# A change to a kernel

A Trainium2 kernel in raw Bass. Each change is traced through the code before it is run; then its result is given, and at the end why.

## The inputs

From the reference program:

~~~python
D_MODEL = 1024
BATCH = 1
SEQ = 256
DEPTH = 1
HEAD_DIM = 64
MIX_WIDTH = D_MODEL
A_WIDTH = D_MODEL // 4
A_HEADS = A_WIDTH // HEAD_DIM
A_DK = HEAD_DIM
A_DV = HEAD_DIM
B_WIDTH = D_MODEL // 2
B_BLOCKS = B_WIDTH // HEAD_DIM
B_CONV = 4
LRU_C = 8.0
C_WIDTH = MIX_WIDTH - A_WIDTH - B_WIDTH
C_HEADS = C_WIDTH // HEAD_DIM
C_DV = HEAD_DIM
C_DK = C_DV // 2
C_GATE_RANK = 16
C_GATE_NORM = 16.0
CHUNK = 64
D_FF = 2688
FFN_CONV = 3
EPS = 1e-6
F_FLOOR = 1e-20
IN_SIZES = (A_HEADS * A_DK, A_HEADS * A_DK, A_HEADS * A_DV, A_HEADS * A_DV,
            B_WIDTH, B_WIDTH,
            C_HEADS * C_DK, C_HEADS * C_DK, C_WIDTH, C_WIDTH, C_GATE_RANK)
IN_SPLITS = tuple(int(s) for s in np.cumsum(IN_SIZES)[:-1])
IN_COLS = int(sum(IN_SIZES))
DEPTH_2 = 2
BLK = 128
GRID_W = 64
WIN_HEADS = 4
WIN_KV_HEADS = 2
WINDOW = 128
MLA_HEADS = 4
MLA_Q_RANK = 256
MLA_KV_RANK = 128
MLA_NOPE = 64
MLA_ROPE = 32
MLA_V = 64
AX_HEADS = 4
AX_KV_HEADS = 2
DIFF_HEADS = 4
DIFF_QK = 32
def setup_inputs(seed=0):
    out = dict(first_inputs(seed))
    for name, value in second_inputs(seed + 1).items():
        if name != "x":
            out[name + "_2"] = value
    return out
def setup_inputs(seed=0):
    import zlib
    import numpy as np
    out = dict(_drawn_inputs(seed))
    spreads = {}
    factors = {'hgrn_norm': 3.765,
     'rg_b_a': 8.0,
     'rg_b_x': 4.866,
     'gla_b_gate': 4.128,
     'gla_norm': 3.719,
     'win_sink_2': 8.0,
     'mla_q_norm_2': 8.0,
     'mla_kv_norm_2': 8.0,
     'ax_q_norm_2': 8.0,
     'ax_k_norm_2': 8.0,
     'diff_subln_2': 8.0}
    for name, (base, spread) in spreads.items():
        noise = np.random.default_rng([zlib.crc32(name.encode()), seed]).standard_normal(out[name].shape)
        drawn = base * np.exp(spread * noise) if base else spread * noise
        out[name] = jnp.asarray(drawn.astype(out[name].dtype))
    for name, factor in factors.items():
        out[name] = (out[name] * factor).astype(out[name].dtype)
    return out
~~~

## The kernel

This version passes the check below. Parts that the changes do not touch are left out, as marked.

~~~python
from contextlib import ExitStack
import numpy as np
import concourse.bass as bass
from concourse import mybir
from concourse.alu_op_type import AluOpType as ALU
F32 = mybir.dt.float32
BF16 = mybir.dt.bfloat16
I32 = mybir.dt.int32
F32R = mybir.dt.float32r
ACT = mybir.ActivationFunctionType
X = mybir.AxisListType.X
P = 128
S = 256
M = S // P
D = 1024
KD = D // P
HALF = 512
# ... lines 18 to 25 left out
LEVELS = [1, 2, 4, 8, 16, 32, 64, 128]
LEV_N = len(LEVELS) + 1
# ... lines 28 to 44 left out
WCOLS = 256
# ... lines 46 to 49 left out
PWIN_V, PAX_V, PAX_Q, PAX_K, PKR, PDF_V = 0, 128, 256, 512, 640, 672
BESIDE = [(c, z) for c in range(5, len(IN2_CHUNKS)) for z in range(2)]
FFN_TILES = [FT1] + [FT2] * (2 * LAYERS)
# ... lines 53 to 64 left out
CHUNK_NO = {c: i for i, c in enumerate(CHUNKS)}
# ... lines 66 to 71 left out
UNITS = [(kind, m, pr) for kind in KINDS for m in range(M) for pr in range(4 if kind == "dif" else 2)]
# ... lines 73 to 110 left out
        self.sem, self.n, self.at, self.counted = sem, 0, {}, False
    def one(self, event=None, by=1):
        self.n += by
        self.at[event] = self.n
        return by
# ... lines 116 to 122 left out
def program(nc, A, C, out):
    ctx = ExitStack()
    with ctx:
        def sb(name, shape, dt=F32):
            return ctx.enter_context(nc.sbuf_tensor(name, shape, dt))
        bank = [ctx.enter_context(nc.psum_tensor(f"bank{i}", [P, HALF], F32)) for i in range(8)]
        signals = []
        def signal(name):
            signals.append(Signal(ctx.enter_context(nc.semaphore(name))))
            return signals[-1]
        own_v, own_a, own_p = signal("vector_own"), signal("scalar_own"), signal("pool_own")
# ... lines 134 to 141 left out
        wt_high, wt_low_v, wt_low_p = signal("weights_high"), signal("weights_low_vector"), signal("weights_low_pool")
        dn_high, dn_low = signal("down_high"), signal("down_low")
        t_done, tok_done = signal("feature_product_done"), signal("token_product_done")
# ... lines 145 to 154 left out
        cleared_p, first_cols_turned, first_cols_ok = signal("cleared"), signal("mix_gain_transposed"), signal("mix_gain_copied")
        cols_turned, cols_ok = signal("columns_transposed"), signal("columns_copied")
        t_copied_v, t_copied_a = signal("features_copied_vector"), signal("features_copied_scalar")
        tok_copied_a = signal("tokens_copied_scalar")
        softplus_ok, lb_exp, lb_ok, lb_diff = signal("softplus_done"), signal("bound_exp"), signal("bound_done"), signal("bound_diff")
        forget_sig, key_sig, forget_in = signal("forget_sigmoid"), signal("key_sigmoid"), signal("forget_scaled")
        z_done, z_in, z_log, forget_log, cum_ok = signal("gate_logit_done"), signal("gate_logit_copied"), signal("gate_log"), signal("forget_log"), signal("cumulated")
        dist_in, decay_ok, q_decayed, k_decayed = signal("distance_done"), signal("decay_done"), signal("q_decayed"), signal("k_decayed")
        scored, selected, o_done = signal("scores_done"), signal("scores_selected"), signal("heads_done")
# ... lines 164 to 169 stand in the diff
            "lru_remainder", "lru_root", "lru_gelu", "lru_input", "lru_state", "lru_out", "lru_high"))
        proj_v, proj_a = signal("projection_copied_vector"), signal("projection_copied_scalar")
        axial_var, axial_dev, axial_ok = signal("axial_variance"), signal("axial_deviation"), signal("axial_scales")
        lam_sum, lam_exp, small_ok = signal("lambda_sums"), signal("lambda_exp"), signal("lambda_and_sink_done")
# ... lines 174 to 180 left out
        st_gu = [sb(f"st_gu{i}", [P, KD * WCOLS]) for i in range(2)]
        hi_gu = [sb(f"hi_gu{i}", [P, KD * WCOLS], F32R) for i in range(2)]
        lo_gu = [sb(f"lo_gu{i}", [P, KD * WCOLS], F32R) for i in range(2)]
# ... lines 184 to 189 left out
        hi_out3 = sb("hi_out3", [P, KD * WCOLS], F32R)
        lo_out3 = sb("lo_out3", [P, KD * WCOLS], F32R)
# ... lines 192 to 195 left out
        hi_out2, lo_out2 = over("hi_out2", KD * WCOLS, at_proj), over("lo_out2", KD * WCOLS, at_proj + 4 * KD * WCOLS)
        hi_dn = [over(f"hi_dn{i}", D, (at_down, at_proj)[i // 2] + 4 * D * (i % 2)) for i in range(RING)]
        lo_dn = [over(f"lo_dn{i}", D, (at_down, at_proj)[i // 2] + 4 * (KD * WCOLS + D * (i % 2))) for i in range(RING)]
# ... lines 199 to 204 left out
        zeros = sb("zeros", [P, HALF], BF16)
# ... lines 206 to 216 left out
        gbo = sb("gbo", [P, M, D])
# ... lines 218 to 245 left out
        ig = proj[:, :, 0:D]
        gq, gk, lf = c(3, S), c(3, S), c(3, S)
        cum = c(2, 3, S)
        dd, ee = c(3 * S), c(3 * S)
        qs = c(2, 3, S)
        ks = c(2, 3, S)
# ... lines 252 to 259 left out
        spl, lb, oml, lbt = c(4), c(2), c(2), c(2)
# ... lines 261 to 264 left out
        gbt, ra, xc, gi = g4[:, 0:4, :], g4[:, 4:8, :], b4[:, 0:4, :], b4[:, 4:8, :]
# ... lines 266 to 268 left out
        e3 = ee.rearrange("p (a b) -> p a b", a=3)
        z2, a2, z3 = dd[:, 0:S], dd[:, S:2 * S], dd[:, 2 * S:3 * S]
        def xp(b):
            return xpv[:, b // 2, b % 2, :]
        def col(name, i=0, count=1):
            return par1[:, PAR_AT[name] + i:PAR_AT[name] + i + count]
# ... lines 275 to 294 left out
        SCALE_A, SCALE_B, SCALE_C, SCALE_D = HD ** -0.5, (NOPE + ROPE) ** -0.5, HD ** -0.5, 32 ** -0.5
# ... lines 296 to 312 left out
        def copied_views(b, l, c, m):
            dst, src = proj[:, m, TOKENS2[c]:TOKENS2[c] + width_of(CHUNK_NO["in2", l, c])], b[:, 0:width_of(CHUNK_NO["in2", l, c])]
            if c == 0:
                dst = dst.rearrange("p (b a d) -> p b a d", b=2, a=2)
                src = src.rearrange("p (a b d) -> p b a d", a=2, b=2)
            return dst, src
# ... lines 319 to 325 stand in the diff
        def third_place(c):
            return CHUNKS[c][0] != "in2" and CHUNKS[c][2] == 2
        def high_of(c):
# ... lines 329 to 331 left out
        def width_of(c):
# ... lines 333 to 337 left out
            return WCOLS
# ... lines 339 to 342 left out
        def split_view(t_, c):
            return t_[:, :] if width_of(c) == WCOLS else cols_view(t_, c)
        def split_views(tensors, c):
            kind, _, j = CHUNKS[c]
            heads = {2: 2, 6: 4, 7: 4}.get(j) if kind == "in2" else None
# ... lines 348 to 391 left out
        def wait_used(eng, c):
# ... lines 393 to 395 left out
            elif kind == "t" or kind == "in2" and j in FEATURES2:
                eng.wait_ge(t_done.sem, t_done[c, 1 if width_of(c) == WCOLS else 0])
            else:
                eng.wait_ge(tok_done.sem, tok_done[c, 1])
# ... lines 400 to 414 left out
        def wait_summed(eng, i, m, h):
# ... lines 416 to 418 left out
            else:
                eng.wait_ge(tok_done.sem, tok_done[CHUNK_NO[kind, st, 2 * h + 1], m])
        def sync_program(sp):
# ... lines 422 to 491 left out
            sp.wait_ge(cleared_p.sem, cleared_p["gates"])
# ... lines 493 to 503 left out
            sp.wait_ge(lru_state.sem, lru_state[3])
# ... lines 505 to 533 left out
        def pool_program(pool):
            def weights_low(c):
                pool.wait_ge(wt_high.sem, wt_high[c])
                for staged, high, low in split_views([st_gu[c % 2], high_of(c), low_of(c)], c):
                    i = pool.tensor_tensor(low, staged, high.bitcast(F32), ALU.subtract)
                i.then_inc(wt_low_p.sem, wt_low_p.one(c))
            for g in range(2):
                pool.memset(wab[g], 0.0).then_inc(cleared_p.sem, cleared_p.one("gates" if g == 1 else None))
            pool.memset(ones[:, :], 1.0).then_inc(cleared_p.sem, cleared_p.one("ones"))
            pool.memset(zeros[:, :], 0.0).then_inc(cleared_p.sem, cleared_p.one("zeros"))
            pool.memset(xpv, 0.0).then_inc(cleared_p.sem, cleared_p.one("xp"))
            weights_low(0)
# ... lines 546 to 565 stand in the diff
                pool.tensor_tensor(sil[:, m, :], sil[:, m, :], gain_bc, ALU.mult).then_inc(gate_gained.sem, gate_gained.one(m))
            def axial_gains(l, m):
                axh = proj[:, m, PAX_Q:PAX_Q + 384].rearrange("p (h d) -> p h d", d=HD)
                pool.tensor_tensor(axh, axh, bc(hr[:, m, 2:8], 2, HD), ALU.mult).then_inc(own_p.sem, own_p.one())
# ... lines 570 to 572 left out
            def rotate(m, a, b_, cosv, sinv, heads, event=None):
# ... lines 574 to 583 left out
                last = pool.tensor_tensor(b_, b_, t1, ALU.add)
                if event is None:
                    last.then_inc(own_p.sem, own_p.one())
                else:
                    last.then_inc(rotated.sem, rotated.one(event))
# ... lines 589 to 618 left out
        def tensor_program(pe):
# ... lines 620 to 700 left out
            def gate_up_tokens(f, j, m, event=None, turned=None):
# ... lines 702 to 712 left out
                done = tok_gate_up if m == 0 else up_done
                i.then_inc(done.sem, done.one(g))
            def down(f, j, m):
                g, last = tile_no(f, j), j == FFN_TILES[f] - 1
# ... lines 717 to 759 left out
            pe.wait_ge(cleared_p.sem, cleared_p["zeros"])
# ... lines 761 to 772 left out
            pe.wait_ge(t_copied_a.sem, t_copied_a["q1"])
# ... lines 774 to 780 left out
            i.then_inc(t_done.sem, t_done.one((3, 0)))
            pe.wait_ge(t_copied_a.sem, t_copied_a["lr"])
            pe.wait_ge(gates_loaded.sem, gates_loaded["all"])
            pe.wait_ge(t_copied_a.sem, t_copied_a["f1"])
            pe.matmul(bank[7][:, 0:S], wup[0:LR_RANK, :], lr[0:LR_RANK, :], start=True, stop=True).then_inc(z_done.sem, z_done.one(0))
            def chunk(j):
                c = 4 + j
                if j < 4:
                    for z in range(2):
                        if j == 0:
                            if z == 1:
                                pe.wait_ge(z_in.sem, z_in[0])
                        else:
                            pe.wait_ge(t_copied_a.sem, t_copied_a[c - 1, z])
                        t_block(c, z, 6 + z)
# ... lines 796 to 803 stand in the diff
            def slot_of(b, r, pr):
                return (2 * pr + b, r * P) if b < 2 else (2 + b, pr * P)
            def scores(lev, pr, kt, qt, narrow=(False, True)):
                qq, kk = (gq, gk) if lev == 0 else (qs[:, lev % 2], ks[:, lev % 2])
                for b, r in ((0, 0), (1, 0), (0, 1), (1, 1), (0, 2), (2, 0), (1, 2), (3, 0)):
# ... lines 809 to 811 left out
                    bk, c0 = slot_of(b, r, pr)
                    i = pe.matmul(bank[bk][:, c0:c0 + P], kk[base:base + rws, blk, kt * P:(kt + 1) * P],
                                  qq[base:base + rws, blk, qt * P:(qt + 1) * P], start=True, stop=True)
                if narrow[-1]:
                    i.then_inc(scored.sem, scored.one((lev, pr)))
            def outputs(m, part, vt):
                if part == 1:
                    pe.matmul(bank[6 + m][:, :], zeros[:, 0:P], zeros[:, :], start=True, stop=False, skip_group_check=True)
                for b in range(4):
                    for r, (head, _, _, _) in enumerate(BANK_HEADS[b]):
                        v0 = (head * HD) if head < 4 else 512 + (head - 4) * HD
                        i = pe.matmul(bank[6 + m][:, head * HD:(head + 1) * HD], scoreT[:, part, BANK_SLOT[b] + r, :], ig[:, vt, v0:v0 + HD],
                                      start=(part == 0), stop=(part != 1), skip_group_check=True)
# ... lines 825 to 835 stand in the diff
            chunk(0)
            pe.wait_ge(t_copied_v.sem, t_copied_v["q2"])
            pe.wait_ge(t_copied_a.sem, t_copied_a["k2"])
            pe.wait_ge(forget_in.sem, forget_in[0])
            for lev in range(LEV_N):
                if lev:
                    pe.wait_ge(q_decayed.sem, q_decayed[lev])
                    pe.wait_ge(k_decayed.sem, k_decayed[lev])
                if 0 < lev < LEV_N - 1:
                    pe.wait_ge(selected.sem, selected[lev - 1, 3])
                if lev < LEV_N - 1:
                    scores(lev, 0, 0, 0)
# ... lines 848 to 854 stand in the diff
                    fill(7, 3)
                    pe.wait_ge(selected.sem, selected[lev - 1, 3])
                    scores(lev, 0, 0, 1, (True,))
                    outputs(0, 0, 0)
# ... lines 859 to 867 stand in the diff
                cn = CHUNK_NO["out", 0, j]
                hv, lv = cols_view(high_of(cn), cn), cols_view(low_of(cn), cn)
                ts = slice(m * P, (m + 1) * P)
                wait_low(pe, cn)
                for k in blocks:
                    i = mm3(bank[2 * m + j // 2][:, (j % 2) * WCOLS:(j % 2 + 1) * WCOLS], (xTh[:, k, ts], xTl[:, k, ts]), (hv[:, k, :], lv[:, k, :]),
                            k == 2 and j % 2 == 0, k == KD - 1, skip_group_check=True)
                if blocks[-1] == KD - 1:
                    i.then_inc(tok_done.sem, tok_done.one((cn, m)))
# ... lines 877 to 887 left out
            for m in range(M):
                for j in range(2):
                    out_part(m, j, (0, 1, 6, 7))
                for j in range(2, 4):
                    token_half(CHUNK_NO["out", 0, j], m, bank[2 * m + 1][:, (j % 2) * WCOLS:(j % 2 + 1) * WCOLS])
# ... lines 893 to 905 left out
            def mixers(l):
                i = 3 + 3 * l
                def half(c, z):
# ... lines 909 to 920 left out
                    p.then_inc(t_done.sem, t_done.one((cn, z)))
                def axial_turn(w):
# ... lines 923 to 927 left out
                    for b in range(2 - w):
                        for m in range(M):
                            src = proj[:, m, PAX_Q + b * P:PAX_Q + (b + 1) * P] if w == 0 else proj[:, m, PAX_K:PAX_K + P]
# ... lines 931 to 956 left out
                def latent_turn(w, p0):
# ... lines 958 to 962 left out
                    src = (mq, mkk)[w]
# ... lines 964 to 967 left out
                def logits(u):
# ... lines 969 to 988 left out
                    if biased:
                        for v in (u, u + 1):
                            pr = UNITS[v][2]
# ... lines 992 to 994 left out
                    for z in range(2):
                        for v in (u, u + 1):
                            pr = UNITS[v][2]
# ... lines 998 to 1017 left out
                def weighted(u):
                    kind, m, pr = UNITS[u]
# ... lines 1020 to 1114 left out
        def scalar_program(act):
            def weights_high(c):
                act.wait_ge(wt_loaded[c % 2].sem, wt_loaded[c % 2][c])
                used = before_in_ring(c)
                if used is not None and used >= 0:
                    wait_used(act, used)
                for staged, high in split_views([st_gu[c % 2], high_of(c)], c):
                    i = act.activation(high, staged, ACT.Copy)
                i.then_inc(wt_high.sem, wt_high.one(c))
# ... lines 1124 to 1182 left out
            def first_downs(f):
                if f % 2 == 0:
                    last = CHUNK_NO["out" if f == 0 else "out2", 0 if f == 0 else (f - 2) // 2, 3]
                    act.wait_ge(tok_done.sem, tok_done[last, 1])
                for j in range(2):
                    down_weights_high(tile_no(f, j))
            def ffn(f):
# ... lines 1190 to 1192 left out
                for m in range(M):
                    for g in range(tile_no(f, 0), tile_no(f, by_tokens)):
                        done = tok_gate_up if m == 0 else up_done
                        act.wait_ge(done.sem, done[g])
                        act.activation(nonlin[:, g % 2, m * P:(m + 1) * P], bank[(4, 6)[m] + g % 2][:, 0:P], ACT.Silu).then_inc(
                            nonlin_done.sem, nonlin_done.one((g, m)))
                for j in range(by_tokens):
                    g = tile_no(f, j)
                    act.wait_ge(act_turned.sem, act_turned[g])
                    act.activation(actTh[:, g % RING, :], bank[4 + g % 2][:, S:2 * S], ACT.Copy).then_inc(prod_high.sem, prod_high.one(g))
# ... lines 1203 to 1205 left out
                for j in range(by_tokens, tiles):
# ... lines 1207 to 1209 left out
                    act.activation(nonlin[:, t, :], gate[:, S:2 * S], ACT.Copy).then_inc(gate_side.sem, gate_side.one(g))
                    act.wait_ge(gate_summed.sem, gate_summed[g])
                    if f == 0:
                        act.activation(conv[:, t, :], nonlin[:, t, :], ACT.Identity, scale=parc[:, 2, j:j + 1], bias=parc[:, 3, j:j + 1]).then_inc(
# ... lines 1214 to 1219 left out
                    act.activation(act32[:, t, :], up[:, S:2 * S], ACT.Copy).then_inc(up_side.sem, up_side.one(g))
# ... lines 1221 to 1224 left out
                    act.activation(actTh[:, g % RING, :], act32[:, t, :], ACT.Copy).then_inc(prod_high.sem, prod_high.one(g))
# ... lines 1226 to 1236 left out
            act.activation(spl, col("rg_lambda", 0, 4), ACT.Exp, scale=-1.0).then_inc(own_a.sem, own_a.one())
# ... lines 1238 to 1240 left out
            act.activation(spl, spl, ACT.Ln, bias=1.0).then_inc(own_a.sem, own_a.one())
            act.wait_ge(own_a.sem, own_a.n)
            act.activation(spl, spl, ACT.Copy, scale=-8.0).then_inc(softplus_ok.sem, softplus_ok.one(0))
            act.wait_ge(t_done.sem, t_done[0, 1])
            act.activation(gq[:, 1, :], bank[5][:, 0:S], ACT.Copy).then_inc(t_copied_a.sem, t_copied_a.one("q1"))
            weights_high(2)
            act.wait_ge(t_done.sem, t_done[1, 1])
            act.activation(zf[:, 1, :], bank[7][:, 0:S], ACT.Copy).then_inc(t_copied_a.sem, t_copied_a.one("f1"))
            weights_high(3)
            act.wait_ge(t_copied_v.sem, t_copied_v["f0"])
            act.wait_ge(t_copied_a.sem, t_copied_a["f1"])
            act.activation(ee[:, 0:512], zf.rearrange("p a b -> p (a b)"), ACT.Sigmoid).then_inc(forget_sig.sem, forget_sig.one(0))
            act.activation(gk[:, 0:2, :], zf, ACT.Sigmoid, scale=-1.0).then_inc(key_sig.sem, key_sig.one(0))
            act.wait_ge(t_done.sem, t_done[2, 1])
            act.activation(gk[:, 2, :], bank[5][:, 0:S], ACT.Copy).then_inc(t_copied_a.sem, t_copied_a.one("k2"))
            weights_high(4)
            act.wait_ge(t_done.sem, t_done[3, 0])
            act.activation(lr[0:LR_RANK, :], bank[6][0:LR_RANK, 0:S], ACT.Copy).then_inc(t_copied_a.sem, t_copied_a.one("lr"))
            weights_high(5)
# ... lines 1260 to 1263 left out
            act.activation(a2, a2, ACT.Exp, scale=-1.0).then_inc(own_a.sem, own_a.one())
            act.wait_ge(own_a.sem, own_a.n)
            act.activation(a2, a2, ACT.Ln, bias=1.0).then_inc(z_log.sem, z_log.one(0))
            act.activation(lf[:, 0:2, :], lf[:, 0:2, :], ACT.Ln).then_inc(forget_log.sem, forget_log.one(0))
            act.wait_ge(cleared_p.sem, cleared_p["xp"])
            def decays(lev):
                act.wait_ge(dist_in.sem, dist_in[lev])
                act.activation(dd, dd, ACT.Abs).then_inc(own_a.sem, own_a.one())
                act.wait_ge(own_a.sem, own_a.n)
                if lev > 1:
# ... lines 1274 to 1292 stand in the diff
                    act.wait_ge(lru_gated.sem, lru_gated[g, pair])
                    for b in (2 * pair, 2 * pair + 1):
                        i = act.activation(dst[:, b, :], bank[6 + pair][:, (b % 2) * S:(b % 2 + 1) * S], ACT.Sigmoid, bias=col(bias, b))
                    i.then_inc(lru_gate_ok.sem, lru_gate_ok.one((g, pair)))
            def head_squares(m, part, sq):
                act.wait_ge(o_done.sem, o_done[m, part])
                if m == 0:
# ... lines 1300 to 1306 stand in the diff
                    head_squares(0, 0, ee)
# ... lines 1308 to 1315 stand in the diff
                        i = act.activation(aa[:, b, :], ra[:, b, :], ACT.Exp, scale=spl[:, b:b + 1])
# ... lines 1317 to 1339 stand in the diff
            act.activation(xTh[:, 2:6, :], gi, ACT.Copy).then_inc(lru_high.sem, lru_high.one(0))
            head_squares(1, 2, dd)
            act.wait_ge(head_var.sem, head_var[0])
            act.activation(hrs, hsum, ACT.Sqrt).then_inc(head_dev.sem, head_dev.one(0))
            act.wait_ge(gate_gained.sem, gate_gained[1])
            weights_high(CHUNK_NO["out", 0, 2])
            for j, dst in enumerate((0, 1, 6, 7)):
                act.wait_ge(heads_turned.sem, heads_turned[j])
                act.activation(xTh[:, dst, :], bank[4 + j][:, 0:S], ACT.Copy).then_inc(heads_high.sem, heads_high.one(j))
            weights_high(CHUNK_NO["out", 0, 3])
            act.preload_act_table(ACT.Sqrt)
# ... lines 1351 to 1354 left out
            def mixers(l):
                def project(c, z):
                    cn, b = CHUNK_NO["in2", l, c], (bank[(0, 2)[c] + z] if c < 2 else bank[6 + z])
                    done = t_done if c in FEATURES2 else tok_done
                    act.wait_ge(done.sem, done[cn, z])
                    if c not in FEATURES2:
                        dst, src = copied_views(b, l, c, z)
                        p = act.activation(dst, src, ACT.Copy)
                    elif c == 5 or c == 3:
                        at = z if c == 5 else 2
                        act.activation(cT[:, at, :], b[:, 0:S], ACT.Copy, scale=lat_gain[:, at:at + 1])
                        p = act.activation(sqT[:, at, :], b[:, 0:S], ACT.Square)
                    else:
                        dst, scale = {2: (winq, SCALE_A), 6: (difq, SCALE_D), 7: (difk, 1.0)}[c]
                        p = act.activation(dst[:, z, :], b[:, 0:S], ACT.Copy, scale=scale)
                    p.then_inc(proj_a.sem, proj_a.one((l, c, z)))
                def exponentials(u):
                    kind, m, pr = UNITS[u]
# ... lines 1373 to 1376 left out
                    for z in range(2):
                        p = act.activation(pb[:, u % LOGIT_BANKS, z * S:(z + 1) * S], bank[u % LOGIT_BANKS][:, z * S:(z + 1) * S], ACT.Exp,
                                           bias=nm[:, z:z + 1], accum_out=sm[:, z:z + 1])
# ... lines 1380 to 1383 left out
                def probabilities(u):
# ... lines 1385 to 1387 left out
                    act.activation(ptb[:, u % 2, :], bank[3][:, :], ACT.Copy).then_inc(prob_copied.sem, prob_copied.one((l, u)))
# ... lines 1389 to 1392 left out
                act.activation(hr[:, :, 2:8], hr[:, :, 2:8], ACT.Sqrt).then_inc(axial_dev.sem, axial_dev.one(l))
# ... lines 1394 to 1404 left out
                for s in range(units):
                    if s + 1 < units:
                        exponentials(s + 1)
                    if s == 3:
                        act.wait_ge(lat_var.sem, lat_var[l])
                        act.activation(lat, lat, ACT.Sqrt).then_inc(lat_dev.sem, lat_dev.one(l))
# ... lines 1411 to 1413 left out
                    if s in (3, 5):
# ... lines 1415 to 1417 left out
                        act.activation(n[:, m, 0:384], bank[5][:, 0:384], ACT.Copy, scale=lat[:, m, 0:1]).then_inc(
# ... lines 1419 to 1427 left out
                    if s == units - 2:
                        act.wait_ge(sub_var.sem, sub_var[l])
                        act.activation(hq[:, :, 0:4], hq[:, :, 0:4], ACT.Sqrt).then_inc(sub_dev.sem, sub_dev.one(l))
# ... lines 1431 to 1441 left out
        def vector_program(dve):
            def weights_low(c):
                if c in low_by_pool:
                    return
                dve.wait_ge(wt_high.sem, wt_high[c])
                for staged, high, low in split_views([st_gu[c % 2], high_of(c), low_of(c)], c):
                    i = dve.tensor_tensor(low, staged, high.bitcast(F32), ALU.subtract)
                i.then_inc(wt_low_v.sem, wt_low_v.one(c))
# ... lines 1450 to 1453 left out
            def own():
                dve.wait_ge(own_v.sem, own_v.n)
# ... lines 1456 to 1460 left out
            def add(i, m, h):
# ... lines 1462 to 1561 left out
            def ffn(f):
# ... lines 1563 to 1578 left out
                for j in range(by_tokens, tiles):
# ... lines 1580 to 1582 left out
                    dve.tensor_tensor(nonlin[:, t, :], nonlin[:, t, :], gate[:, 0:S], ALU.add).then_inc(gate_summed.sem, gate_summed.one(g))
                    if f == 0:
                        for tap in (1, 0):
# ... lines 1586 to 1591 left out
                            dve.scalar_tensor_tensor(out=cs, in0=nonlin[:, t, 0:S - lag], scalar=parc[:, tap, j:j + 1], in1=cs,
                                                     op0=ALU.mult, op1=ALU.add).then_inc(conv_v.sem, conv_v.one((g, tap)))
                    dve.wait_ge(up_side.sem, up_side[g])
                    dve.tensor_tensor(act32[:, t, :], act32[:, t, :], up[:, 0:S], ALU.add).then_inc(own_v.sem, own_v.one())
# ... lines 1596 to 1618 left out
            dve.reciprocal(lbt, lb).then_inc(own_v.sem, own_v.one())
            own()
            dve.tensor_tensor(lbt, lb, lbt, ALU.mult).then_inc(own_v.sem, own_v.one())
            own()
            dve.tensor_tensor(lb, lbt, lbt, ALU.subtract).then_inc(own_v.sem, own_v.one())
            own()
            dve.tensor_scalar(oml, lb, -1.0, 1.0, ALU.mult, ALU.add).then_inc(lb_ok.sem, lb_ok.one(0))
            dve.wait_ge(t_done.sem, t_done[0, 0])
            dve.tensor_copy(gq[:, 0, :], bank[1][:, 0:S]).then_inc(t_copied_v.sem, t_copied_v.one("q0"))
            weights_low(2)
            dve.wait_ge(t_done.sem, t_done[1, 0])
            dve.tensor_copy(zf[:, 0, :], bank[6][:, 0:S]).then_inc(t_copied_v.sem, t_copied_v.one("f0"))
            weights_low(3)
            dve.wait_ge(t_done.sem, t_done[2, 0])
            dve.tensor_scalar(gq[:, 2, :], bank[4][:, 0:S], 32 ** -0.5, None, ALU.mult).then_inc(t_copied_v.sem, t_copied_v.one("q2"))
# ... lines 1634 to 1636 left out
            for b in range(2):
                dve.tensor_scalar(gk[:, b, :], gk[:, b, :], oml[:, b:b + 1], None, ALU.mult)
                dve.tensor_scalar(lf[:, b, :], ee[:, b * S:(b + 1) * S], oml[:, b:b + 1], lb[:, b:b + 1], ALU.mult, ALU.add).then_inc(
                    own_v.sem, own_v.one())
            own()
            dve.tensor_scalar(lf[:, 0:2, :], lf[:, 0:2, :], F_FLOOR, None, ALU.max).then_inc(forget_in.sem, forget_in.one(0))
            weights_low(4)
            dve.wait_ge(z_done.sem, z_done[0])
            dve.tensor_scalar(z2, bank[7][:, 0:S], col("gla_b_gate"), None, ALU.add).then_inc(z_in.sem, z_in.one(0))
            dve.wait_ge(z_in.sem, z_in[0])
            dve.tensor_scalar(z3, z2, 0.0, 1.0 / 16, ALU.min, ALU.mult).then_inc(own_v.sem, own_v.one())
            weights_low(5)
            dve.wait_ge(z_log.sem, z_log[0])
            own()
            dve.scalar_tensor_tensor(out=lf[:, 2, :], in0=a2, scalar=-1.0 / 16, in1=z3, op0=ALU.mult, op1=ALU.add).then_inc(own_v.sem, own_v.one())
            own()
            dve.wait_ge(forget_log.sem, forget_log[0])
            dve.wait_ge(mask_loaded.sem, mask_loaded["all"])
            for w in range(2):
                k = dve.tensor_tensor_scan(cum[:, w].rearrange("p a b -> p (a b)"), keep[:, w].rearrange("p a b -> p (a b)"),
                                           lf.rearrange("p a b -> p (a b)"), 0.0, ALU.mult, ALU.add)
            k.then_inc(cum_ok.sem, cum_ok.one(0))
            def decays(lev):
                s_ = LEVELS[lev - 1]
                cw = cum[:, 0 if s_ <= CHUNK // 2 else 1].rearrange("p a (n w) -> p (a n) w", w=2 * s_)
                mid = bc(cw[:, :, s_ - 1], 2, 2 * s_)
                if lev == 1:
                    dve.wait_ge(cum_ok.sem, cum_ok[0])
# ... lines 1665 to 1675 stand in the diff
                bk, c0 = (2 * pr + b, 0) if b < 2 else (2 + b, 0 if both else pr * P)
                if both:
                    o = scoreT[:, 0:2, sl, :]
                    p3 = bank[bk][:, 0:2 * P].rearrange("p (a b) -> p a b", a=2)
                    w = 2
                else:
                    o = scoreT[:, dst, sl:sl + w, :]
                    p3 = bank[bk][:, c0:c0 + w * P].rearrange("p (a b) -> p a b", a=w)
                dve.wait_ge(scored.sem, scored[lev, pr if not both else 1])
                if lev:
                    dve.wait_ge(selected.sem, selected[lev - 1, 3])
                if lev == 0:
                    i = dve.tensor_tensor(o, p3, bc(ident[:, :], 1, w), ALU.mult)
                elif dst == 2:
                    i = dve.tensor_copy(o, p3)
                else:
# ... lines 1692 to 1702 stand in the diff
                        k.then_inc(own_v.sem, own_v.one())
                    else:
                        k.then_inc(lru_conv.sem, lru_conv.one(b))
            def head_sums(m, sq):
# ... lines 1707 to 1734 stand in the diff
                        rm = ra[:, 2 * m:2 * m + 2, :]
                        k = dve.scalar_tensor_tensor(out=rm, in0=rm, scalar=1.0, in1=xpv[:, m, :, 0:S], op0=ALU.add, op1=ALU.mult)
# ... lines 1737 to 1749 stand in the diff
            dve.wait_ge(head_dev.sem, head_dev[0])
            dve.reciprocal(hrs, hrs).then_inc(own_v.sem, own_v.one())
            own()
            dve.wait_ge(gate_gained.sem, gate_gained[1])
            for m in range(M):
                o3 = o_tok[:, m, 0:HALF]
                dve.tensor_tensor(o3.rearrange("p (h d) -> p h d", d=HD), bank[6 + m][:, :].rearrange("p (h d) -> p h d", d=HD),
                                  bc(hrs[:, m, :], 2, HD), ALU.mult).then_inc(own_v.sem, own_v.one())
                own()
                dve.tensor_tensor(o3, o3, sil[:, m, :], ALU.mult).then_inc(heads_ok.sem, heads_ok.one(m))
            weights_low(CHUNK_NO["out", 0, 2])
            for j, dst in enumerate((0, 1, 6, 7)):
                dve.wait_ge(heads_high.sem, heads_high[j])
                dve.tensor_tensor(xTl[:, dst, :], bank[4 + j][:, 0:S], xTh[:, dst, :].bitcast(F32), ALU.subtract).then_inc(mix_low.sem, mix_low.one(j))
            weights_low(CHUNK_NO["out", 0, 3])
# ... lines 1765 to 1768 left out
            def mixers(l):
                def project(c, z):
                    cn, b = CHUNK_NO["in2", l, c], (bank[(0, 2)[c] + z] if c < 2 else bank[6 + z])
                    done = t_done if c in FEATURES2 else tok_done
                    dve.wait_ge(done.sem, done[cn, z])
                    if c not in FEATURES2:
                        p = dve.tensor_copy(*copied_views(b, l, c, z))
                    elif c == 3:
                        p = dve.tensor_copy(wink, b[:, 0:S])
                    else:
                        dst, scale = {2: (winq, SCALE_A), 6: (difq, SCALE_D), 7: (difk, 1.0)}[c]
                        p = dve.tensor_scalar(dst[:, z, :], b[:, 0:S], scale, None, ALU.mult)
                    p.then_inc(proj_v.sem, proj_v.one((l, c, z)))
                def axial_squares(m):
                    axh = proj[:, m, PAX_Q:PAX_Q + 384]
                    dve.tensor_tensor(sq2, axh, axh, ALU.mult).then_inc(own_v.sem, own_v.one())
                    own()
                    dve.tensor_reduce(hq[:, m, 2:8], sq2.rearrange("p (h d) -> p h d", d=HD), X, ALU.add).then_inc(own_v.sem, own_v.one())
                    own()
                def lambda_and_sink():
# ... lines 1789 to 1791 left out
                    dve.tensor_tensor(sq, lp[:, 0:4:2, :], lp[:, 1:4:2, :], ALU.mult).then_inc(own_v.sem, own_v.one())
                    own()
                    dve.tensor_reduce(lsum, sq, X, ALU.add).then_inc(lam_sum.sem, lam_sum.one(l))
                    dve.tensor_scalar(nsink, gv["win_sink_2"], -1.0, None, ALU.mult).then_inc(own_v.sem, own_v.one())
                    dve.wait_ge(lam_exp.sem, lam_exp[l])
                    dve.tensor_tensor(lam, lexp[:, 0:1], lexp[:, 1:2], ALU.subtract).then_inc(own_v.sem, own_v.one())
                    own()
                    dve.tensor_tensor(lam, lam, gv["init"][:, 0:1], ALU.add).then_inc(small_ok.sem, small_ok.one(l))
                def maxima(u):
                    kind, m, pr = UNITS[u]
# ... lines 1802 to 1804 left out
                    if kind == "win":
                        p.then_inc(own_v.sem, own_v.one())
# ... lines 1807 to 1809 left out
                def reciprocals(u):
                    kind, m, pr = UNITS[u]
# ... lines 1812 to 1815 left out
                    if kind == "win":
                        dve.tensor_tensor(sm, sm, ex, ALU.add).then_inc(own_v.sem, own_v.one())
                        own()
                    dve.reciprocal(rr, sm).then_inc(own_v.sem, own_v.one())
                    if kind == "dif":
                        own()
                        dve.tensor_scalar(rr[:, 1:2], rr[:, 1:2], lam, None, ALU.mult).then_inc(own_v.sem, own_v.one())
                def outputs(u):
                    kind, m, pr = UNITS[u]
# ... lines 1825 to 1827 left out
                    if kind == "dif":
                        o0 = OUT_COL[kind] + pr * HD
                        dve.tensor_scalar(second, bank[4][:, HD:2 * HD], rr[:, 1:2], None, ALU.mult).then_inc(own_v.sem, own_v.one())
# ... lines 1831 to 1838 left out
                def turned_copy(event, dst, width, scale):
# ... lines 1840 to 1843 left out
                    dve.tensor_scalar(dst, b, scale, None, ALU.mult).then_inc(qk_copied.sem, qk_copied.one(event))
                def latent_variances():
# ... lines 1846 to 1848 left out
                    dve.tensor_scalar(lat[:, :, 1:2], sums[:, :, 1:2], 1.0 / 128, EPS2, ALU.mult, ALU.add).then_inc(lat_var.sem, lat_var.one(l))
# ... lines 1850 to 1973 left out
~~~

## The check

Each version is built for the chip and then run in the instruction-level simulator with its race detector on. The run must end, and the outputs must be finite and agree with the reference within bounds. A version can fail by a data race, a semaphore race, a deadlock, NaN or inf, wrong values, a read of memory that it has not written, or a refusal by the build. The simulator fills memory that was never written with NaN and refuses most reads of bytes that still belong to an earlier tile.

## Change 1, to the kernel above

~~~diff
--- before.py
+++ after.py
@@ -164,6 +164,7 @@
         heads_squared, gate_silu, gate_gained = signal("heads_squared"), signal("gate_silu"), signal("gate_gained")
         head_var, head_dev, heads_ok, heads_turned, heads_high, mix_low = (signal(n) for n in (
             "head_variance", "head_deviation", "heads_normed", "heads_transposed", "heads_high", "mix_low"))
+        lru_tap = signal("rglru_last_tap")
         lru_conv, lru_gated, lru_gate_ok, lru_gx, lru_tanh, lru_square = (signal(n) for n in (
             "lru_conv", "lru_gate_products", "lru_gates", "lru_gated_x", "lru_tanh", "lru_square"))
         lru_rem, lru_root, lru_gelu, lru_u, lru_state, lru_out, lru_high = (signal(n) for n in (
@@ -319,7 +320,7 @@
         def wait_projected(eng, l, c, z):
             s = proj_a if by_scalar(c, z) else proj_v
             eng.wait_ge(s.sem, s[l, c, z])
-        low_by_pool = {CHUNK_NO["t", 0, 0]}
+        low_by_pool = {CHUNK_NO["t", 0, 0], CHUNK_NO["out", 0, 0]}
         def outside_ring(c):
             kind, _, j = CHUNKS[c]
             return kind in ("out", "out2") and j >= 2 or kind == "in2" and j == 2
@@ -546,20 +547,16 @@
             def k_factors(lev):
                 z = lev % 2
                 pool.wait_ge(decay_ok.sem, decay_ok[lev])
+                if lev < LEV_N - 1:
+                    pool.wait_ge(wt_low_v.sem, wt_low_v[lev + 4])
+                else:
+                    pool.wait_ge(lru_rem.sem, lru_rem[0])
                 if lev > 2:
                     pool.wait_ge(scored.sem, scored[lev - 2, 1])
                 pool.tensor_tensor(ks[:, z], gk, e3, ALU.mult).then_inc(k_decayed.sem, k_decayed.one(lev))
-            for lev in range(1, LEV_N):
+            for lev in range(2, LEV_N):
                 k_factors(lev)
-                if lev == 6:
-                    pool.wait_ge(lru_gate_ok.sem, lru_gate_ok[1, 1])
-                    pool.tensor_tensor(gi, gi, xc, ALU.mult).then_inc(lru_gx.sem, lru_gx.one(0))
-            pool.wait_ge(lru_root.sem, lru_root[0])
-            pool.wait_ge(lru_gx.sem, lru_gx[0])
-            pool.tensor_tensor(ra, ra, gi, ALU.mult).then_inc(lru_u.sem, lru_u.one(0))
-            pool.wait_ge(lru_state.sem, lru_state[3])
-            pool.wait_ge(lru_gelu.sem, lru_gelu[0])
-            pool.tensor_tensor(gi, gi, gbt, ALU.mult).then_inc(lru_out.sem, lru_out.one(0))
+            weights_low(12)
             pool.wait_ge(mask_loaded.sem, mask_loaded["all"])
             for m in range(M):
                 pool.wait_ge(gate_silu.sem, gate_silu[m])
@@ -796,8 +793,8 @@
                 else:
                     if j == 4:
                         pe.wait_ge(t_copied_a.sem, t_copied_a[c - 1, 1])
-                    elif j == 5:
-                        pe.wait_ge(lru_gate_ok.sem, lru_gate_ok[1, 1])
+                    elif j in (5, 6):
+                        pe.wait_ge(lru_gate_ok.sem, lru_gate_ok[6 - j, 1])
                     else:
                         pe.wait_ge(tok_copied_a.sem, tok_copied_a[c - 1, 1])
                     token_chunk(c, lambda m: bank[6 + m][:, 0:WCOLS])
@@ -825,11 +822,8 @@
                 i.then_inc(o_done.sem, o_done.one((m, part)))
             def lru_gates(g):
                 for pair in range(2):
-                    if g == 0:
-                        pe.wait_ge(lru_conv.sem, lru_conv[3])
-                        pe.wait_ge(tok_copied_a.sem, tok_copied_a[8, pair])
-                    else:
-                        pe.wait_ge(lru_gate_ok.sem, lru_gate_ok[0, pair])
+                    pe.wait_ge(lru_conv.sem, lru_conv[3])
+                    pe.wait_ge(tok_copied_a.sem, tok_copied_a[9 - g, pair])
                     for b in (2 * pair, 2 * pair + 1):
                         i = pe.matmul(bank[6 + pair][:, (b % 2) * S:(b % 2 + 1) * S], wab[g][:, b, :], xc[:, b, :], start=True, stop=True)
                     i.then_inc(lru_gated.sem, lru_gated.one((g, pair)))
@@ -848,7 +842,6 @@
                     scores(lev, 1, 1, 1)
                 else:
                     pe.wait_ge(tok_copied_a.sem, tok_copied_a[11, 1])
-                    pe.wait_ge(cleared_p.sem, cleared_p["zeros"])
                     fill(7, 4)
                     pe.wait_ge(selected.sem, selected[lev - 1, 1, 0])
                     scores(lev, 0, 0, 1, (False,))
@@ -859,9 +852,8 @@
                     outputs(1, 1, 1)
                 if lev + 1 < 8:
                     chunk(lev + 1)
-                if lev == 3:
-                    lru_gates(0)
-                    lru_gates(1)
+                if lev in (3, 4):
+                    lru_gates(4 - lev)
             pe.wait_ge(selected.sem, selected[LEV_N - 1, 3])
             outputs(1, 2, 0)
             def out_part(m, j, blocks):
@@ -1274,19 +1266,21 @@
                     act.wait_ge(q_decayed.sem, q_decayed[lev - 1])
                     act.wait_ge(k_decayed.sem, k_decayed[lev - 1])
                 act.activation(ee, dd, ACT.Exp, scale=-1.0).then_inc(decay_ok.sem, decay_ok.one(lev))
-            def chunk(j):
+            def half_chunk(j, z):
                 c = 4 + j
                 if j < 4:
-                    for z in range(2):
-                        b = 2 * (j % 2) + z
-                        act.wait_ge(t_done.sem, t_done[c, z])
-                        act.activation(xp(b)[:, 3:3 + S] if j < 2 else gbt[:, b, :], bank[6 + z][:, 0:S], ACT.Copy).then_inc(
-                            t_copied_a.sem, t_copied_a.one((c, z)))
+                    b = 2 * (j % 2) + z
+                    act.wait_ge(t_done.sem, t_done[c, z])
+                    act.activation(xp(b)[:, 3:3 + S] if j < 2 else gbt[:, b, :], bank[6 + z][:, 0:S], ACT.Copy).then_inc(
+                        t_copied_a.sem, t_copied_a.one((c, z)))
                 else:
-                    for m in range(M):
-                        act.wait_ge(tok_done.sem, tok_done[c, m])
-                        act.activation(ig[:, m, (j - 4) * 256:(j - 3) * 256], bank[6 + m][:, 0:WCOLS], ACT.Copy).then_inc(
-                            tok_copied_a.sem, tok_copied_a.one((c, m)))
+                    act.wait_ge(tok_done.sem, tok_done[c, z])
+                    act.activation(ig[:, z, (j - 4) * 256:(j - 3) * 256], bank[6 + z][:, 0:WCOLS], ACT.Copy).then_inc(
+                        tok_copied_a.sem, tok_copied_a.one((c, z)))
+            def last_tap(b):
+                act.wait_ge(t_copied_a.sem, t_copied_a[4 + b // 2, 1])
+                act.activation(xc[:, b, :], xp(b)[:, 3:3 + S], ACT.Identity, scale=col("rg_conv_w", 12 + b), bias=col("rg_conv_b", b)).then_inc(
+                    lru_tap.sem, lru_tap.one(b))
             def lru_gates(g):
                 dst, bias = ((ra, "rg_b_a"), (gi, "rg_b_x"))[g]
                 for pair in range(2):
@@ -1300,7 +1294,8 @@
                     act.wait_ge(q_decayed.sem, q_decayed[LEV_N - 1])
                     act.wait_ge(k_decayed.sem, k_decayed[LEV_N - 1])
                 act.activation(sq[:, 0:HALF], bank[6 + m][:, :], ACT.Square).then_inc(heads_squared.sem, heads_squared.one(m))
-            chunk(0)
+            for z in range(2):
+                half_chunk(0, z)
             decays(1)
             for lev in range(LEV_N):
                 if lev == LEV_N - 1:
@@ -1308,8 +1303,29 @@
                     for m in range(M):
                         act.activation(sil[:, m, :].rearrange("p (a b) -> p a b", a=2),
                                        ig[:, m, :].rearrange("p (a b) -> p a b", a=4)[:, 1:4:2, :], ACT.Silu).then_inc(gate_silu.sem, gate_silu.one(m))
+                    act.preload_act_table(ACT.Sqrt)
+                else:
+                    weights_high(lev + 6)
+                if lev + 1 < 8:
+                    half_chunk(lev + 1, 0)
                 if lev + 2 < LEV_N:
                     decays(lev + 2)
+                if lev == 6:
+                    act.wait_ge(lru_rem.sem, lru_rem[0])
+                    act.activation(ra, ra, ACT.Sqrt).then_inc(lru_root.sem, lru_root.one(0))
+                if lev + 1 < 8:
+                    half_chunk(lev + 1, 1)
+                if lev < 2:
+                    for b in (2 * lev, 2 * lev + 1):
+                        last_tap(b)
+                if lev == 3:
+                    lru_gates(1)
+                if lev == 4:
+                    lru_gates(0)
+                    act.wait_ge(softplus_ok.sem, softplus_ok[0])
+                    for b in range(4):
+                        i = act.activation(xp(b)[:, 0:S], ra[:, b, :], ACT.Tanh, scale=spl[:, b:b + 1])
+                    i.then_inc(lru_tanh.sem, lru_tanh.one(0))
                 if lev == 5:
                     act.wait_ge(lru_gx.sem, lru_gx[0])
                     for b in range(4):
@@ -1317,23 +1333,7 @@
                     i.then_inc(own_a.sem, own_a.one())
                     act.wait_ge(own_a.sem, own_a.n)
                     act.activation(ra, aa, ACT.Square).then_inc(lru_square.sem, lru_square.one(0))
-                if lev < LEV_N - 1:
-                    weights_high(lev + 6)
-                if lev + 1 < 8:
-                    chunk(lev + 1)
-                if lev == 3:
-                    lru_gates(0)
-                    lru_gates(1)
-                if lev == 4:
-                    act.wait_ge(lru_gate_ok.sem, lru_gate_ok[0, 1])
-                    act.wait_ge(softplus_ok.sem, softplus_ok[0])
-                    act.wait_ge(lru_conv.sem, lru_conv[3])
-                    for b in range(4):
-                        i = act.activation(xp(b)[:, 0:S], ra[:, b, :], ACT.Tanh, scale=spl[:, b:b + 1])
-                    i.then_inc(lru_tanh.sem, lru_tanh.one(0))
                 if lev == 6:
-                    act.wait_ge(lru_rem.sem, lru_rem[0])
-                    act.activation(ra, ra, ACT.Sqrt).then_inc(lru_root.sem, lru_root.one(0))
                     act.activation(gbt, gbt, ACT.Gelu_apprx_tanh).then_inc(lru_gelu.sem, lru_gelu.one(0))
             act.wait_ge(lru_out.sem, lru_out[0])
             act.wait_ge(tok_done.sem, tok_done[11, 1])
@@ -1665,11 +1665,11 @@
                 else:
                     dve.wait_ge(decay_ok.sem, decay_ok[lev - 1])
                 dve.tensor_tensor(dd.rearrange("p (n w) -> p n w", w=2 * s_), cw, mid, ALU.subtract).then_inc(dist_in.sem, dist_in.one(lev))
-            def q_factors(lev):
+            def factors(lev, src, dst, done):
                 dve.wait_ge(decay_ok.sem, decay_ok[lev])
                 if lev > 2:
                     dve.wait_ge(scored.sem, scored[lev - 2, 1])
-                dve.tensor_tensor(qs[:, lev % 2], gq, e3, ALU.mult).then_inc(q_decayed.sem, q_decayed.one(lev))
+                dve.tensor_tensor(dst[:, lev % 2], src, e3, ALU.mult).then_inc(done.sem, done.one(lev))
             def select(lev, b, pr, dst, both=False):
                 w = len(BANK_HEADS[b])
                 sl = BANK_SLOT[b]
@@ -1692,11 +1692,10 @@
                     i = dve.copy_predicated(o, bc(mk[:, lev - 1, :], 1, w), p3)
                 i.then_inc(selected.sem, selected.one((lev, b) if b >= 2 else (lev, b, pr)))
             def conv_block(b):
-                dve.wait_ge(t_copied_a.sem, t_copied_a[4 + b // 2, 1])
-                dve.tensor_scalar(xc[:, b, :], xp(b)[:, 3:3 + S], col("rg_conv_w", 12 + b), col("rg_conv_b", b), ALU.mult, ALU.add).then_inc(
-                    own_v.sem, own_v.one())
+                dve.wait_ge(lru_tap.sem, lru_tap[b])
                 for tap in range(3):
-                    own()
+                    if tap:
+                        own()
                     k = dve.scalar_tensor_tensor(out=xc[:, b, :], in0=xp(b)[:, tap:tap + S], scalar=col("rg_conv_w", 4 * tap + b),
                                                  in1=xc[:, b, :], op0=ALU.mult, op1=ALU.add)
                     if tap < 2:
@@ -1707,28 +1706,24 @@
                 dve.wait_ge(heads_squared.sem, heads_squared[m])
                 dve.tensor_reduce(hsum[:, m, :], sq[:, 0:HALF].rearrange("p (h d) -> p h d", d=HD), X, ALU.add).then_inc(own_v.sem, own_v.one())
             decays(1)
-            q_factors(1)
             for lev in range(LEV_N):
                 last = lev == LEV_N - 1
-                if last:
-                    head_sums(0, ee)
+                for pr in range(1 if last else 2):
+                    for b in range(2):
+                        select(lev, b, pr, 2 if last else pr)
+                for b in (2, 3):
+                    select(lev, b, 0, 2 if last else 0, both=not last)
+                if lev == 0:
+                    factors(1, gq, qs, q_decayed)
+                    factors(1, gk, ks, k_decayed)
                 if lev + 2 < LEV_N:
                     decays(lev + 2)
-                for b in range(2):
-                    select(lev, b, 0, 2 if last else 0)
-                if lev + 2 < LEV_N:
-                    q_factors(lev + 2)
-                if not last:
-                    for b in range(2):
-                        select(lev, b, 1, 1)
-                for b in (2, 3):
-                    select(lev, b, 0, 2 if last else 0, both=not last)
-                if not last:
-                    weights_low(lev + 6)
-                if lev in (1, 2):
-                    conv_block(2 * lev - 2)
-                    conv_block(2 * lev - 1)
-                if lev == 5:
+                for b in {1: (0,), 2: (1, 2), 3: (3,)}.get(lev, ()):
+                    conv_block(b)
+                if lev == 4:
+                    dve.wait_ge(lru_gate_ok.sem, lru_gate_ok[1, 1])
+                    dve.tensor_tensor(gi, gi, xc, ALU.mult).then_inc(lru_gx.sem, lru_gx.one(0))
+                if lev == 6:
                     dve.wait_ge(lru_square.sem, lru_square[0])
                     dve.wait_ge(lru_tanh.sem, lru_tanh[0])
                     for m in range(M):
@@ -1737,13 +1732,25 @@
                     k.then_inc(own_v.sem, own_v.one())
                     own()
                     dve.tensor_scalar(ra, ra, -1.0, 2.0 ** -116, ALU.mult, ALU.max).then_inc(lru_rem.sem, lru_rem.one(0))
-                if lev == 7:
+                if lev < 6:
+                    weights_low(lev + 6)
+                if lev + 2 < LEV_N:
+                    factors(lev + 2, gq, qs, q_decayed)
+                if lev == 6:
+                    dve.wait_ge(lru_root.sem, lru_root[0])
+                    dve.wait_ge(lru_gx.sem, lru_gx[0])
+                    dve.tensor_tensor(ra, ra, gi, ALU.mult).then_inc(lru_u.sem, lru_u.one(0))
+                if lev >= 7:
                     dve.wait_ge(lru_u.sem, lru_u[0])
-                    dve.wait_ge(lru_square.sem, lru_square[0])
-                    for b in range(4):
+                    for b in ((0,), (1, 2, 3))[lev - 7]:
                         dve.tensor_tensor_scan(gi[:, b, :], aa[:, b, :], ra[:, b, :], 0.0, ALU.mult, ALU.add).then_inc(lru_state.sem, lru_state.one(b))
+            dve.wait_ge(lru_gelu.sem, lru_gelu[0])
+            dve.wait_ge(lru_state.sem, lru_state[3])
+            dve.tensor_tensor(gi, gi, gbt, ALU.mult).then_inc(lru_out.sem, lru_out.one(0))
+            head_sums(0, ee)
             dve.wait_ge(lru_high.sem, lru_high[0])
             dve.tensor_tensor(xTl[:, 2:6, :], gi, xTh[:, 2:6, :].bitcast(F32), ALU.subtract).then_inc(mix_low.sem, mix_low.one("lru"))
+            weights_low(13)
             head_sums(1, dd)
             own()
             dve.tensor_scalar(hsum, hsum, 1.0 / HD, EPS1, ALU.mult, ALU.add).then_inc(head_var.sem, head_var.one(0))
~~~

### Trace

1. The hunks, in the diff's order.
- 164: new semaphore `lru_tap`.
- 319: the low part of chunk ("out",0,0) moves to Pool.
- 546: Pool `k_factors` runs levels 2 to 8 with new waits. The Pool products on `gi` and `ra` are gone. `weights_low(12)` is added.
- 796, 825, 859: PE issues gates g=1 after `chunk(4)` and g=0 after `chunk(5)`, on banks 6 and 7.
- 848: one `cleared_p["zeros"]` wait is removed.
- 1274 to 1333: ACT splits chunks into halves, adds `last_tap` writing `xc`, and reorders the gates, Tanh and Sqrt.
- 1665 to 1732: DVE gets `factors` (including k for level 1), new conv placement and the products on `gi` and `ra`. `weights_low` there covers 6 to 11, then 13.

2. Weight counts. DVE iteration `lev < 6` gives lows 6 to 11. Pool level 2 waits `wt_low_v[6]` from DVE iteration 0. Level 5 waits [9] from iteration 3, and level 7 waits [11] from iteration 5. Level 8 waits `lru_rem[0]` from iteration 6. Chunks 4 to 11 are the eight `chunk(j)`, and the pool set names ("out",0,0), the next number, 12. DVE does 13 at the end. ACT `weights_high(lev + 6)` covers 6 to 13. The high of 12 needs the ring predecessor, whose lines are left out. If that is 10, PE issued it in iteration 5, before ACT iteration 6 needs it. No cycle shows.

3. Does `k_decayed` with two writers race? DVE adds once by `factors(1, gk, ks, k_decayed)`, then Pool adds for 2 to 8. Pool level 2 waits `decay_ok[2]`. ACT reaches that only after `act.wait_ge(k_decayed.sem, k_decayed[lev - 1])` with lev = 2, so the increments are ordered at run time.
The numbers are a separate question. `one` does `self.n += by; self.at[event] = self.n` in tracing order. If DVE is traced before Pool, level 1 is 1 and levels 2 to 8 are 2 to 8. If Pool is first, levels 2 to 8 are 1 to 7 and level 1 is 8, which PE would wait for without end at level 1. The lines that call the programs and the rest of `Signal` are left out, so this stays open.

4. PSUM banks 6 and 7. PE order is `chunk(4)` (c=8), gates 1, `chunk(5)` (c=9), gates 0, `chunk(6)`.
- Gates 1 wait `tok_copied_a[9 - 1, pair]`, which is [8, pair].
- `chunk(5)` has j=5 and waits `lru_gate_ok[1, 1]`.
- Gates 0 wait [9, pair].
- `chunk(6)` waits `lru_gate_ok[0, 1]`, and `chunk(7)` waits `tok_copied_a[10, 1]`.
ACT drains in the same order: half chunks 4, gates 1, half chunks 5, gates 0. `lru_gate_ok` is therefore (1,0)=1, (1,1)=2, (0,0)=3, (0,1)=4. Each bank is drained before reuse.

5. The removed zeros wait. PE still has `pe.wait_ge(cleared_p.sem, cleared_p["zeros"])` at line 717, earlier on the same queue. Closed.

6. `last_tap` and conv. ACT iteration 0 writes `xc` blocks 0 and 1 after `t_copied_a[4, 1]`, and iteration 1 writes blocks 2 and 3 after [5, 1]. The pads of `xp` were cleared before ACT's `cleared_p["xp"]` wait. DVE waits `lru_tap[b]`, runs tap 0, then waits `own()` before taps 1 and 2. The final tap posts `lru_conv`. Blocks run 0; 1, 2; 3 in iterations 1, 2 and 3. PE waits `lru_conv[3]` before reading `xc`. Identity with a scale and bias column is a form ACT already has. Closed.

7. Scores and factors. At DVE level 0 the selects come first, then both level-1 factors, then `decays(2)`. `ee` is overwritten by ACT `decays(2)` only after `q_decayed[1]` and `k_decayed[1]`. In a middle trip, lev=3, `decays(5)` waits `decay_ok[4]`, then ACT's Exp posts [5], then DVE runs `factors(5, ...)`. `ks[:, 1]` is rewritten for level 5 after `scored[3, 1]`. At the last one, `factors(8)` follows `scored[6, 1]`. No cycle shows here.

8. ACT iteration 4, gates g=0 followed by Tanh. `lru_gates(0)` issues, per pair:
`act.wait_ge(lru_gated.sem, lru_gated[g, pair])`
`i = act.activation(dst[:, b, :], ...ACT.Sigmoid...)` with `dst = ra`, then `lru_gate_ok`.
Next come only `act.wait_ge(softplus_ok.sem, softplus_ok[0])` and
`i = act.activation(xp(b)[:, 0:S], ra[:, b, :], ACT.Tanh, scale=spl[:, b:b + 1])`.
The old block had `act.wait_ge(lru_gate_ok.sem, lru_gate_ok[0, 1])` between them, and that line is deleted. Does another wait stand in for it?
- `softplus_ok` is an old ACT increment made before the loop, so it says nothing about the sigmoids.
- `lru_gated[0, 1]` before pair 1 comes from PE matmuls that waited `lru_conv[3]` and `tok_copied_a[9, 1]`. Neither depends on any g=0 sigmoid.
- The own-semaphore wait in `decays(6)` precedes the sigmoids.
So blocks 0 to 3 of `ra` are written and then read on one queue with no completion wait. The VectorE page of the Trainium skill says that pipeline draining does not make a same-engine read after write safe, and names a ScalarE case seen stale. It also says that one intervening DVE op removed the staleness it measured, so stale values are not certain here: Tanh on block 0 stands behind three later sigmoids. The ordering is still absent. The printed code puts a wait at comparable dependencies, such as `act.wait_ge(own_a.sem, own_a.n)` between Abs and Exp on `dd`, and between the `aa` exponentials and Square.

9. Was the deleted `lru_conv[3]` wait needed? Tanh overwrites `xp`, which DVE conv reads. ACT waited `lru_gated[0, 0]`, and PE waited `lru_conv[3]` before that matmul. This write-after-read is closed. The suspicion on `ra` in step 8 is not.

10. The remaining RG-LRU chain.
- DVE iteration 4 waits `lru_gate_ok[1, 1]`, writes `gi` and posts `lru_gx`.
- ACT iteration 5 waits `lru_gx`, takes `aa`, waits its own semaphore and squares into `ra`.
- DVE iteration 6 waits `lru_square` and `lru_tanh`, then `own()`, and posts `lru_rem`.
- ACT iteration 6 waits that, and Sqrt posts `lru_root`.
- DVE waits `lru_root` and `lru_gx`, and posts `lru_u`.
- Iteration 7 scans block 0 and iteration 8 blocks 1 to 3, both behind `lru_u`.
- The product with `gbt` waits `lru_gelu` and `lru_state[3]`.
Each same-engine dependency in this chain has its own completion wait. The dropped `lru_square` wait is covered through `lru_rem`, `lru_root` and `lru_u`.

11. Does DVE waiting for `lru_root` inside iteration 6 close a cycle? ACT before that Sqrt needs the high of 12, `t`/token half 7 on bank 6 and `dist_in[8]`. PE `chunk(7)` follows `scores(6)`, whose selects precede that DVE wait only after being issued. `dist_in[8]` is posted earlier in DVE iteration 6. `k_decayed[7]` needs only `wt_low_v[11]`. No cycle.

12. Weighing. The fault shown by printed lines on every schedule is the unordered ACT write and read of `ra` at level 4. Ahead of it in time stands only the possibility in step 3, a wait number of 8 at level 1. That depends on a tracing order not printed, and would be a hang. The forecast rests on the `ra` access, which the race detector should report as a data race.

Verdict before the run: it fails with a data race (chance of passing: 14 in 100).

### Result

The version failed with a data race.

~~~text
RaceCondition: Single-core race (core 0)
READ(gbo) without proper synchronization with prior op WRITE(gbo) which is Activation instruction #73, but this READ is only synchronized with Activation instructions through #72.
Prior Instruction I-9055 : ACT Activation wait:S[lru_gate_products]>=3 out=[dt.float32@gbo_set+1024:[[2048, 128], [1, 256]]] in=[dt.float32@bank6_set:[[512, 128], [1, 256]], dt.float32@par1_set+8:[[60, 128], [1, 1]], 1, 0] func=ActivationFunctionType.Sigmoid 
Current Instruction I-9061 : ACT Activation wait:S[softplus_done]>=1 out=[dt.float32@proj_set+1024:[[4416, 128], [1, 256]]] in=[dt.float32@gbo_set+1024:[[2048, 128], [1, 256]], 0, dt.float32@big_set+12448:[[12900, 128], [1, 1]], 0] func=ActivationFunctionType.Tanh 
~~~

## Trying a fix

Step 8 of the trace already found this fault. I-9055 is the g=0, pair 0 Sigmoid (`lru_gate_products` >= 3) writing `ra` block 0 at gbo+1024; I-9061 is the Tanh reading it behind `softplus_done` alone, ordered through Activation #72 while the write is #73.

~~~diff
--- before.py
+++ after.py
@@ -1323,4 +1323,5 @@
                 if lev == 4:
                     lru_gates(0)
+                    act.wait_ge(lru_gate_ok.sem, lru_gate_ok[0, 1])
                     act.wait_ge(softplus_ok.sem, softplus_ok[0])
                     for b in range(4):
~~~

`lru_gate_ok[0, 1]` is count 4, posted by the last g=0 Sigmoid, so all four blocks of `ra` are complete before Tanh, and before the later Exp. No increment is added and the awaited instruction stands earlier on the same queue, so no cycle arises. The run got as far as level 4, which speaks against the hang of step 3. The remaining risk is a later fault in the moved products or in buffer reuse on left-out lines. Chance of passing: 80 in 100.

The patched version passed the check.

The pass confirms that the restored wait orders all four `ra` blocks before the Tanh; the patched version was not run on a chip. It cures the fault and adds no increment. It gives up the overlap of the pair-1 Sigmoids with the Tanh of blocks 0 and 1, for which `lru_gate_ok[0, 0]` would suffice. The rest of the change stays, and the printed code shows no other place to mend.

## Why change 1 failed

The deciding rule is the message's: a same-engine read on ScalarE needs a wait or an explicit drain that covers the completion of the write. The VectorE page of the Trainium skill supports it for chips. Before the change, `act.wait_ge(lru_gate_ok.sem, lru_gate_ok[0, 1])` stood before this Tanh.

Chip harm is unclear: the page measured a stale ScalarE accumulator output used by the next op, but here three other ACT instructions separate each write from its read.

The trace in hindsight. The forecast before the first run was right, and step 8 decided it.
Step 11 is false: "`k_decayed[7]` needs only `wt_low_v[11]`". Pool also waits `decay_ok[7]` and `scored[5, 1]`, and the no-cycle verdict survives that.
Step 5's "at line 717" is false: the zeros wait stands just after the block marked left out to 759, so at 760.
Step 10's "Each same-engine dependency in this chain has its own completion wait" is too wide: the `aa` exponentials read the same `ra` behind `lru_gx`, which does not depend on the g=0 Sigmoids. The own-semaphore wait in ACT's `decays(7)` covers them instead. The DVE product in iteration 4 likewise reads the `xc` that DVE wrote behind `lru_gate_ok[1, 1]`, which follows `lru_conv[3]` through PE.
Reaching the level-4 Sigmoid settles step 3's tracing doubt: a level-1 wait for 8 would have stopped earlier. Step 2's ring predecessor rested on left-out lines and a guess. The patched version keeps those lines and passed, so no deadlock came of it.

To carry over. When a block moves next to its producer on the same ScalarE queue and loses a wait, check that some remaining wait covers the producer's completion; an old increment or a wait for the producer's inputs does not.
